# A change to a kernel

A Trainium2 kernel in Tile. Each change is traced through the code before it is run; then its result is given, and at the end why.

## The inputs

From the reference program:

~~~python
D_MODEL = 1024
BATCH = 1
SEQ = 1024
DEPTH = 1
GLA_HEADS = 4
GLA_DK = 64
GLA_DV = 128
GLA_RANK = 16
GLA_TAU = 16.0
GLA_CHUNK = 64
SGU_GROUPS = 4
SGU_DC = 128
SGU_CHUNK = 128
D_FF = 4 * D_MODEL
EPS = 1e-6
GLA_QK = GLA_HEADS * GLA_DK
GLA_V = GLA_HEADS * GLA_DV
SGU_W = SGU_GROUPS * SGU_DC
D_MIX = GLA_V + SGU_W
IN_SIZES = (GLA_QK, GLA_QK, GLA_V, GLA_V, GLA_RANK, GLA_RANK, SGU_W, SGU_W)
D_IN = GLA_QK * 2 + GLA_V * 2 + GLA_RANK * 2 + SGU_W * 2
SPLIT_POINTS = (GLA_QK, 2 * GLA_QK, 2 * GLA_QK + GLA_V, 2 * GLA_QK + 2 * GLA_V,
                2 * GLA_QK + 2 * GLA_V + GLA_RANK, 2 * GLA_QK + 2 * GLA_V + 2 * GLA_RANK,
                2 * GLA_QK + 2 * GLA_V + 2 * GLA_RANK + SGU_W)
_first_inputs = first_inputs
_narrow_inputs = first_inputs
D_MIX_2 = 2 * D_MODEL
D_SSM = D_MIX_2 // 2
SSM_HEAD_DIM = 64
SSM_HEADS = D_SSM // SSM_HEAD_DIM
SSM_GROUPS = 2
SSM_HEADS_PER_GROUP = SSM_HEADS // SSM_GROUPS
D_STATE = 128
D_CONV = 5
CHUNK = 128
def setup_inputs(seed=0):
    out = dict(first_inputs(seed))
    for name, value in second_inputs(seed + 1).items():
        if name != "x":
            out[name + "_2"] = value
    for name, value in third_inputs(seed + 2).items():
        if name != "x":
            out[name + "_3"] = value
    return out
def setup_inputs(seed=0):
    import zlib
    import numpy as np
    out = dict(_drawn_inputs(seed))
    spreads = {}
    factors = {}
    for name, (base, spread) in spreads.items():
        noise = np.random.default_rng([zlib.crc32(name.encode()), seed]).standard_normal(out[name].shape)
        drawn = base * np.exp(spread * noise) if base else spread * noise
        out[name] = __import__('jax').numpy.asarray(drawn.astype(out[name].dtype))
    for name, factor in factors.items():
        out[name] = (out[name] * factor).astype(out[name].dtype)
    return out
~~~

## The kernel

This version passes the check below. Parts that the changes do not touch are left out, as marked.

~~~python
import math
from contextlib import ExitStack
import numpy as np
import concourse.bass as bass
import concourse.tile as tile
from concourse import mybir
from concourse._compat import with_exitstack
from concourse.masks import make_identity
F32 = mybir.dt.float32
F32R = mybir.dt.float32r
BF16 = mybir.dt.bfloat16
U8 = mybir.dt.uint8
I32 = mybir.dt.int32
AF = mybir.ActivationFunctionType
OP = mybir.AluOpType
AX = mybir.AxisListType
PSUM = bass.MemoryType.PSUM
DRAM = bass.MemoryType.DRAM
S = 1024
NT = 8
ROW_BUFS = 34
LOW = 2000
A = 3
MAN = ('PE', 'DVE', 'Activation', 'Pool')
PCOLS = {}
_n = 0
for _name, _w in (
    ("nm", 8), ("ba", 4), ("glag", 4), ("sgug", 4), ("nmlp", 8),
    ("leg", 8), ("leb", 8), ("cw2", 60), ("cb2", 12), ("subln", 1), ("ssg", 8),
    ("ln3", 8), ("cw3", 248), ("cb3", 8), ("cng", 8), ("cnb", 8), ("bpw", 8), ("lb", 16),
    ("on", 8), ("peg", 8),
):
    PCOLS[_name] = (_n, _w)
    _n += _w
NPCOL = _n
class Kern:
    def __init__(self, ctx, tc, a):
# ... lines 38 to 41 left out
        self.cst = e(tc.tile_pool(name="cst", bufs=1))
        self.big = e(tc.tile_pool(name="big", bufs=2))
        self.rows = e(tc.tile_pool(name="rows", bufs=ROW_BUFS))
        self.sm = e(tc.tile_pool(name="sm", bufs=2))
        self.ps = e(tc.tile_pool(name="ps", bufs=2, space=PSUM))
        self.dr = e(tc.tile_pool(name="dr", bufs=1, space=DRAM))
        c = self.cst
        self.pv = c.tile([128, NPCOL], F32, name="pv")
        self.ident = c.tile([128, 128], F32, name="ident")
        make_identity(nc, self.ident)
    def consts(self):
        self.nc.sync.dma_start(self.pv, self.a["params"])
    def row(self, dt=F32, name="r", shape=(128, 1024)):
        return self.rows.tile(list(shape), dt, name=name, tag="row")
    def mm(self, shape=(128, 1024)):
        return self.ps.tile(list(shape), F32, name="mm", tag="mm")
    def tp(self, shape=(128, 4, 128)):
        return self.ps.tile(list(shape), F32, name="tp", tag="tp")
    def ax(self, shape=(128, 4, 128)):
        return self.ps.tile(list(shape), F32, name="ax", tag="ax")
    def small(self, shape, name, dt=F32, bufs=2):
        return self.sm.tile(list(shape), dt, name=name, tag=name, bufs=bufs)
    def p(self, name, i=0, n=1):
        o, w = PCOLS[name]
        return self.pv[:, o + i:o + i + n]
    def dram(self, name, shape, dt=F32):
        return self.dr.tile(list(shape), dt, name=name, tag=name)
    def bcast_row(self, name, n, off=0, dst=None):
        src = self.a[name]
        if dst is None:
            dst = self.row(name="bc_" + name)[:, :n]
        self.nc.sync.dma_start(dst, bass.AP(tensor=src.tensor, offset=src.offset + off, ap=[[0, 128], [1, n]]))
        return dst
    def weights(self, src, shape):
        nc = self.nc
        low = nc.gpsimd if self.pool_low else nc.vector
        raw = self.big.tile([128, 2048], F32, name="wraw", tag="wraw")
        nc.sync.dma_start(raw, src)
        hi = self.big.tile([128, 2048], F32R, name="whi", tag="whi")
        lo = self.big.tile([128, 2048], F32R, name="wlo", tag="wlo")
        for s in (slice(0, 1024), slice(1024, 2048)):
            nc.scalar.copy(hi[:, s], raw[:, s])
            low.tensor_sub(lo[:, s], raw[:, s], hi[:, s].bitcast(F32))
        v = lambda t: t.rearrange("p (k c) -> p k c", k=shape[0])
        return v(hi), v(lo)
    def mm3(self, out, lhs, rhs, first=True, last=True):
        t = self.nc.tensor
        t.matmul(out, lhs[0], rhs[0], start=first, stop=False)
        t.matmul(out, lhs[0], rhs[1], start=False, stop=False)
        t.matmul(out, lhs[1], rhs[0], start=False, stop=last)
    def proj_t(self, w, j, hT, m=128):
        out = self.mm((m, 1024))
        nk = len(hT)
        for h in range(2):
            for k in range(nk):
                s = slice(h * 512, h * 512 + 512)
                c = slice(j * m, j * m + m)
                self.mm3(out[:, s], (w[0][:, k, c], w[1][:, k, c]), (hT[k][0][:, s], hT[k][1][:, s]),
                         k == 0, k == nk - 1)
        return out
    def proj_t2(self, w, hT, mid=None):
        out = [self.mm(), self.mm()]
        for h in range(2):
            if h and mid:
                mid()
            s = slice(h * 512, h * 512 + 512)
            for j in range(2):
                c = slice(j * 128, j * 128 + 128)
                for k in range(8):
                    self.mm3(out[j][:, s], (w[0][:, k, c], w[1][:, k, c]), (hT[k][0][:, s], hT[k][1][:, s]), k == 0, k == 7)
        return out
    def proj_n(self, w, hT, toks, n, out=None):
        if out is None:
            out = self.mm((128, len(toks), n))
        nk = len(hT)
        for i, t in enumerate(toks):
            s = slice(t * 128, t * 128 + 128)
            for k in range(nk):
                self.mm3(out[:, i], (hT[k][0][:, s], hT[k][1][:, s]), (w[0][:, k], w[1][:, k]),
                         k == 0, k == nk - 1)
        return out
    def split(self, src, name="h", pool=False):
        hi, lo = self.row(F32R, name + "h"), self.row(F32R, name + "l")
        self.nc.scalar.copy(hi, src)
        (self.nc.gpsimd if pool else self.nc.vector).tensor_sub(lo, src, hi.bitcast(F32))
        return hi, lo
    def rsqrt(self, ssq, shape, scale, eps, name="rs"):
        nc = self.nc
        if len(shape) > 2:
            r = self.row(name=name, shape=[128, 3] + shape[1:])
            v, y, t = r[:, 0], r[:, 1], r[:, 2]
        else:
            v, y, t = (self.small(shape, name + x) for x in "vyt")
        k, d = 0.703952253, 1.0 + 3.1e-7
        nc.vector.tensor_scalar(v, ssq, scale, eps, op0=OP.mult, op1=OP.add)
        nc.vector.tensor_scalar(y.bitcast(I32), v.bitcast(I32), 1, None, op0=OP.logical_shift_right)
        nc.vector.tensor_scalar(y.bitcast(I32), y.bitcast(I32), -1, 0x5F1FFFF9, op0=OP.mult, op1=OP.add)
        for c, e in ((-1.0, 2.38924456), (-0.5 * k ** 3 * d, 1.5 * k * d)):
            nc.vector.tensor_mul(t, y, y)
            nc.vector.scalar_tensor_tensor(t, t, c, v, op0=OP.mult, op1=OP.mult)
            nc.vector.scalar_tensor_tensor(y, t, e, y, op0=OP.add, op1=OP.mult)
        return y
    def rms_rows(self, X, t0, eps, out=None, n=2):
        rs = self.rms_stats(X, t0, eps, n)
        for i in range(n):
            self.nc.vector.tensor_scalar((out or X)[t0 + i], X[t0 + i], rs[:, i:i + 1], None, op0=OP.mult)
    def rms_stats(self, X, t0, eps, n=2):
        ssq = self.small([128, n], f"ssq{n}r", bufs=4)
        for i in range(n):
            self.nc.scalar.activation(self.sm.tile([128, 1024], BF16, name="junk", tag="cb"), X[t0 + i], AF.Square, accum_out=ssq[:, i:i + 1])
        return self.rsqrt(ssq, [128, n], 1.0 / 1024, eps, f"rs{n}r")
    def ln_stats(self, X, t0, eps, sums):
        m = self.small([128, 2], "lnm", bufs=4)
        self.nc.vector.tensor_scalar(m, sums, -1.0 / 1024, None, op0=OP.mult)
        ssq = self.small([128, 2], "ssq2r", bufs=4)
        for i in range(2):
            self.nc.scalar.activation(self.sm.tile([128, 1024], BF16, name="junk", tag="cb"), X[t0 + i], AF.Square, bias=m[:, i:i + 1], accum_out=ssq[:, i:i + 1])
        return m, self.rsqrt(ssq, [128, 2], 1.0 / 1024, eps, "rs2r")
    def new_hT(self):
        return [(self.row(F32R, "hTh"), self.row(F32R, "hTl")) for _ in range(8)]
# ... lines 162 to 180 left out
    def load_rows(self, src, ts=range(8)):
        X = []
        for t in ts:
            r = self.row(name="X")
            self.nc.sync.dma_start(r, src[t * 128:t * 128 + 128])
            X.append(r)
        return X
    def out_add(self, X, mixT, wname, g0, banks=False):
# ... lines 189 to 194 left out
                        self.proj_n(w, mixT, (t,), 512, p)
                        x = X[t][:, c * 512:c * 512 + 512]
                        self.nc.vector.tensor_add(x, p[:, 0], x)
                    continue
                p = self.proj_n(w, mixT, (t0, t0 + 1), 512)
                for i in range(2):
                    x = X[t0 + i][:, c * 512:c * 512 + 512]
                    self.nc.vector.tensor_add(x, p[:, i], x)
    def out_last(self, X, mixT, wname, done, pre, sums=None):
        w = [self.weights(self.a[wname + "_l"][i], (2, 1024)) for i in range(2)]
        for ts, ks in ((range(4), range(4)), (range(4, 8), range(2)), (range(4, 8), range(2, 4))):
            for t in ts:
                p = self.mm()
                for c in range(2):
                    s = slice(c * 512, c * 512 + 512)
                    for k in ks:
                        m = mixT[k]
                        tc = slice(t * 128, t * 128 + 128)
                        self.mm3(p[:, s], (m[0][:, tc], m[1][:, tc]), (w[k // 2][0][:, k % 2, s], w[k // 2][1][:, k % 2, s]),
                                 k == ks[0], k == ks[-1])
                if ks[-1] == 3 and sums is not None:
                    self.nc.vector.scalar_tensor_tensor(X[t], p, 0.0, X[t], op0=OP.add, op1=OP.add, accum_out=sums[:, t:t + 1])
                else:
                    self.nc.vector.tensor_add(X[t], p, X[t])
                if ks[-1] == 3:
                    with self.tc.high_priority():
                        done(t)
            if ks[-1] == 1:
                self.first = pre()
    def mix_load(self, d, k0):
        out = []
        for k in range(4):
            r = self.row(name="mixr")
            self.nc.sync.dma_start(r, d[k0 + k])
            out.append(r)
        return out
    def mix_rows(self, d, k0):
        return [self.split(r, "mx") for r in self.mix_load(d, k0)]
    def gate2(self, p, out):
        t = self.row(name="gt")
        self.nc.scalar.activation(t, p, AF.Tanh, scale=0.5)
        self.nc.vector.scalar_tensor_tensor(out, t, 1.0, p, op0=OP.add, op1=OP.mult)
def block(f):
    def g(K, X):
        with K.tc.tile_pool(name=f.__name__, bufs=1) as K.blk:
            return f(K, X)
    return g
@block
def block1(K, X):
    nc, a = K.nc, K.a
    hT = K.new_hT()
    mixd = K.dram("mixd1", [8, 128, 1024])
    gated = K.dram("gated1", [4, 128, 1024])
    kd, qd = K.dram("kd1", [4, 64, 1024]), K.dram("qd1", [4, 64, 1024])
    vd = K.dram("vd1", [4, 128, 8, 128])
    X, wv = [], []
    for g in range(2):
        X += K.load_rows(a["x"], range(4 * g, 4 * g + 4))
        if not g:
            K.consts()
        wv.append(K.weights(a["w_in1"][8 + g], (8, 256)))
    for q in range(2):
        for t0 in (4 * q, 4 * q + 2):
            K.rms_rows(X, t0, 1e-6)
        K.turn(hT, q, X, "nm")
        for g in range(2):
            p = K.proj_n(wv[g], hT, range(q * 4, q * 4 + 4), 256)
            r = K.row(name="v", shape=(128, 4, 2, 128))
            nc.scalar.copy(r.rearrange("p a b c -> p (a b c)"), p.rearrange("p a b -> p (a b)"))
            for j in range(2):
                nc.sync.dma_start(vd[2 * g + j][:, q * 4:q * 4 + 4], r[:, :, j])
    waf = K.blk.tile([128, 8, 32], F32, name="waf")
    nc.sync.dma_start(waf, a["w_a1"])
    wah, wal = (K.blk.tile([128, 8, 32], F32R, name=n) for n in ("wah", "wal"))
    nc.scalar.copy(wah, waf)
    nc.vector.tensor_sub(wal, waf, wah.bitcast(F32))
    p = K.proj_t((wah, wal), 0, hT, 32)
    aT = K.blk.tile([32, 1024], F32, name="aT")
    nc.scalar.copy(aT, p)
    w2 = K.blk.tile([32, 4, 128], F32, name="w2a")
    nc.gpsimd.memset(w2, 0.0)
    nc.sync.dma_start(w2[0:16, :, 0:64], a["w_a2f"])
    nc.sync.dma_start(w2[16:32, :, 64:128], a["w_a2b"])
    scm = K.blk.tile([128, 1024], BF16, name="scm")
    nc.gpsimd.memset(scm, 1.0)
    scm3 = scm.rearrange("p (n c) -> p n c", c=64)
    nc.gpsimd.memset(scm3[0:64, :, 0:1], 0.0)
    nc.gpsimd.memset(scm3[64:128, :, 63:64], 0.0)
    jp = K.row(name="jp", shape=(128, 128))
    nc.gpsimd.iota(jp, pattern=[[1, 128]], base=0, channel_multiplier=-1, allow_small_or_imprecise_dtypes=True)
    mk = K.blk.tile([128, 2, 128], U8, name="mk1")
    nc.vector.tensor_scalar(mk[:, 0], jp, 0.0, None, op0=OP.is_ge)
    nc.vector.tensor_scalar(mk[:, 1], jp, 0.0, None, op0=OP.is_lt)
    nc.vector.memset(mk[0:64, 0, 64:128], 0)
    nc.vector.memset(mk[64:128, 1, 0:64], 0)
    hg = K.small([128, 4], "hglag", bufs=1)
    nc.vector.tensor_scalar(hg, K.p("glag", 0, 4), 0.5, None, op0=OP.mult)
    for dst, gi, sc in ((kd, 6, 1.0), (qd, 7, 0.125)):
        w = K.weights(a["w_in1"][gi], (8, 256))
        for j in range(2):
            p = K.proj_t(w, j, hT)
            r = K.row(name="kq")
            nc.scalar.activation(r, p, AF.Copy, scale=sc)
            nc.sync.dma_start(dst[2 * j:2 * j + 2].rearrange("h d t -> (h d) t"), r)
    v3 = lambda t: t.rearrange("p (n c) -> p n c", c=64)
    def decays(h):
        e, m = K.row(name="le"), K.row(name="lm")
        for s in range(2):
            sl = slice(s * 512, s * 512 + 512)
            p = K.ax((128, 512))
            nc.tensor.matmul(p, w2[:, h], aT[:, sl], start=True, stop=True)
            nc.scalar.activation(e[:, sl], p, AF.Abs, bias=K.p("ba", h))
            nc.vector.tensor_scalar(m[:, sl], p, K.p("ba", h), 0.0, op0=OP.add, op1=OP.min)
        nc.scalar.activation(e, e, AF.Exp, scale=-1.0)
        nc.scalar.activation(e, e, AF.Ln, bias=1.0)
        nc.vector.tensor_sub(m, m, e)
        c = K.row(name="cum")
        nc.vector.tensor_tensor_scan(c[0:64], scm[0:64], m[0:64], 0.0, op0=OP.mult, op1=OP.add)
        nc.vector.tensor_tensor_scan(c[64:128, ::-1], scm[64:128, ::-1], m[64:128, ::-1], 0.0, op0=OP.mult, op1=OP.add)
        return c
    def gla_load(h):
        kk, qq, V = K.row(name="kk"), K.row(name="qq"), K.row(name="V", shape=(128, 8, 128))
        for u in range(2):
            nc.sync.dma_start(kk[64 * u:64 * u + 64], kd[h])
            nc.sync.dma_start(qq[64 * u:64 * u + 64], qd[h])
        nc.sync.dma_start(V, vd[h])
        return kk, qq, V
    def gla_prep(c, kk, qq):
        c3 = v3(c)
        cm, cl, dec = (K.small([128, 16], n) for n in ("cm", "cl", "dec"))
        nc.vector.tensor_copy(cm[0:64], c3[0:64, :, 32])
        nc.vector.tensor_copy(cm[64:128], c3[64:128, :, 31])
        nc.vector.tensor_copy(cl[0:64], c3[0:64, :, 63])
        nc.vector.tensor_copy(cl[64:128], c3[64:128, :, 0])
        nc.scalar.activation(dec, cl, AF.Exp, scale=1.0 / 16)
        qi, ki, kl = (K.row(name=n) for n in ("qi", "ki", "kl"))
        nc.vector.tensor_tensor(v3(kl), c3, cl[:, :, None].to_broadcast([128, 16, 64]), op=OP.subtract)
        nc.scalar.activation(kl, kl, AF.Exp, scale=-1.0 / 16)
        nc.vector.tensor_mul(kl, kl, kk)
        nc.vector.tensor_tensor(v3(qi), c3, cm[:, :, None].to_broadcast([128, 16, 64]), op=OP.subtract)
        nc.scalar.activation(ki, qi, AF.Exp, scale=-1.0 / 16)
        nc.vector.tensor_mul(ki, ki, kk)
        nc.scalar.activation(qi, qi, AF.Exp, scale=1.0 / 16)
        nc.vector.tensor_mul(qi, qi, qq)
        nc.scalar.activation(c, c, AF.Exp, scale=1.0 / 16)
        nc.gpsimd.tensor_mul(c, c, qq)
        return dec, qi, ki, kl
    def gla(h, qb, V, dec, qi, ki, kl):
        kn = K.row(name="kn", shape=(128, 8, 128))
        for half in range(2):
            p = K.tp()
            for i in range(4):
                t = half * 4 + i
                nc.tensor.transpose(p[:, i], kl[:, t * 128:t * 128 + 128], K.ident)
            nc.scalar.copy(kn[:, half * 4:half * 4 + 4], p)
        kv = [K.row(name="kv", shape=(128, 8, 128)) for _ in range(2)]
        for q in range(2):
            for u in range(2):
                p = K.ax()
                pr = slice(64 * u, 64 * u + 64)
                for i in range(4):
                    t = q * 4 + i
                    nc.tensor.matmul(p[:, i], kn[pr, t], V[pr, t], start=True, stop=True)
                nc.scalar.copy(kv[q][:, u::2], p)
        AT = K.row(name="AT", shape=(128, 8, 128))
        nc.gpsimd.memset(AT, 0.0)
        for half in range(2):
            for dr in range(2):
                p = K.ax()
                for i in range(4):
                    s = slice((half * 4 + i) * 128, (half * 4 + i) * 128 + 128)
                    pr = slice(64 * dr, 64 * dr + 64)
                    nc.tensor.matmul(p[:, i], ki[pr, s], qi[pr, s], start=True, stop=True)
                nc.vector.copy_predicated(AT[:, half * 4:half * 4 + 4], mk[:, dr:dr + 1].to_broadcast([128, 4, 128]), p)
        Si = [K.row(name="Si", shape=(128, 8, 128)) for _ in range(2)]
        at = lambda L, n: L[n // 8][:, n % 8]
        nc.gpsimd.memset(at(Si, 0)[0:64], 0.0)
        nc.gpsimd.memset(at(Si, 15)[64:128], 0.0)
        for n in range(15):
            f, b = slice(0, 64), slice(64, 128)
            m = 15 - n
            nc.vector.scalar_tensor_tensor(at(Si, n + 1)[f], at(Si, n)[f], dec[f, n:n + 1], at(kv, n)[f], op0=OP.mult, op1=OP.add)
            nc.vector.scalar_tensor_tensor(at(Si, m - 1)[b], at(Si, m)[b], dec[b, m:m + 1], at(kv, m)[b], op0=OP.mult, op1=OP.add)
        on = K.row(name="on", shape=(128, 8, 128))
        for half in range(2):
            p = K.ax()
            for i in range(4):
                t = half * 4 + i
                nc.tensor.matmul(p[:, i], AT[:, t], V[:, t], start=True, stop=False, skip_group_check=True)
                for u in range(2):
                    n = 2 * t + u
                    nc.tensor.matmul(p[64 * u:64 * u + 64, i], qb[:, n * 64:n * 64 + 64], at(Si, n), start=False, stop=True, skip_group_check=True)
            nc.scalar.copy(on[:, half * 4:half * 4 + 4], p)
        sq = K.row(name="osq", shape=(128, 8, 128))
        nc.gpsimd.tensor_mul(sq, on, on)
        ssq = K.small([128, 8], "ssq8")
        nc.vector.tensor_reduce(ssq, sq, axis=AX.X, op=OP.add)
        rs = K.rsqrt(ssq, [128, 8], 1.0 / 128, 1e-6, "rs8")
        nc.vector.tensor_tensor(on, on, rs[:, :, None].to_broadcast([128, 8, 128]), op=OP.mult)
        return on
    def gla_out(h, on):
        gt = K.row(name="gl")
        nc.sync.dma_start(gt, gated[h])
        for half in range(2):
            p = K.tp()
            for i in range(4):
                nc.tensor.transpose(p[:, i], on[:, half * 4 + i], K.ident)
            s = slice(half * 512, half * 512 + 512)
            nc.vector.scalar_tensor_tensor(gt[:, s], p.rearrange("p a b -> p (a b)"), hg[:, h:h + 1], gt[:, s], op0=OP.mult, op1=OP.mult)
        return gt
    def gates(g):
        w = K.weights(a["w_in1"][4 + g], (8, 256))
        for j in range(2):
            p = K.proj_t(w, j, hT)
            r = K.row(name="g1")
            K.gate2(p, r)
            nc.sync.dma_start(gated[2 * g + j], r)
    wsT = K.blk.tile([128, 4, 128], F32, name="wsT")
    nc.sync.dma_start(wsT, a["wsT"])
    bsB = K.blk.tile([128, 4, 128], F32, name="bsB")
    K.bcast_row("bs", 512, dst=bsB.rearrange("p a b -> p (a b)"))
    sv = [K.row(name="sv", shape=(128, 2, 512)) for _ in range(4)]
    def sgu_v(g):
        w = K.weights(a["w_in1"][g], (8, 256))
        for q in range(2):
            p = K.proj_n(w, hT, range(q * 4, q * 4 + 4), 256)
            for i in range(2):
                nc.scalar.activation(sv[q * 2 + i][:, :, g * 256:g * 256 + 256], p[:, 2 * i:2 * i + 2], AF.Gelu)
    def sgu_norm():
        for r in range(4):
            f = sv[r].rearrange("p a (g c) -> p (a g) c", g=4)
            sq = K.row(name="svsq", shape=(128, 8, 128))
            nc.gpsimd.tensor_mul(sq, f, f)
            ssq = K.small([128, 8], "ssq8")
            nc.vector.tensor_reduce(ssq, sq, axis=AX.X, op=OP.add)
            rs = K.rsqrt(ssq, [128, 8], 1.0 / 128, 1e-6, "rs8")
            nc.vector.tensor_tensor(f, f, rs[:, :, None].to_broadcast([128, 8, 128]), op=OP.mult)
    def sgu(n):
        w = K.weights(a["w_in1"][2 + n], (8, 256))
        for j in range(2):
            g = 2 * n + j
            p = K.proj_t(w, j, hT)
            su = K.row(name="su")
            nc.scalar.activation(su, p, AF.Gelu)
            mx = K.row(name="sgu")
            for h in range(2):
                p = K.ax()
                for i in range(4):
                    t = h * 4 + i
                    nc.tensor.matmul(p[:, i], sv[t // 2][:, t % 2, g * 128:g * 128 + 128], wsT[:, g], start=True, stop=True)
                o = mx[:, h * 512:h * 512 + 512]
                nc.vector.scalar_tensor_tensor(o.rearrange("p (a b) -> p a b", a=4), p, K.p("sgug", g),
                                               bsB[:, g:g + 1].to_broadcast([128, 4, 128]), op0=OP.mult, op1=OP.add)
            nc.gpsimd.tensor_mul(mx, mx, su)
            nc.sync.dma_start(mixd[4 + g], mx)
    C, L, o, mix = [None] * 4, [None] * 4, [None] * 4, []
    def start(h):
        C[h] = decays(h)
        L[h] = gla_load(h)
    def run(h):
        P = gla_prep(C[h], *L[h][:2])
        o[h] = gla(h, C[h], L[h][2], *P)
        C[h] = L[h] = None
    def end(h):
        mix.append(gla_out(h, o[h]))
        o[h] = None
    start(0)
    gates(0)
    run(0)
    start(1)
    sgu_v(0)
    end(0)
    run(1)
    start(2)
    sgu_v(1)
    sgu_norm()
    end(1)
    run(2)
    gates(1)
    start(3)
    end(2)
    sgu(0)
    run(3)
    sgu(1)
    X = K.load_rows(a["x"])
    end(3)
    K.out_add(X, [K.split(m, "mx") for m in mix], "w_out1", 0)
    mix = K.mix_rows(mixd, 4)
    xn = {}
    def done(t):
        if t == 5:
            K.turn(hT, 0, [xn[i] for i in range(4)], "nmlp")
        if t % 2:
            for i in (t - 1, t):
                xn[i] = K.row(name="xn")
            K.rms_rows(X, t - 1, 1e-6, xn)
    def mlp1(u):
        return K.weights(a["w_mlp1"][u], (8, 256))
    del hT
    hT = K.new_hT()
    K.out_last(X, mix, "w_out1", done, lambda: mlp1(0))
    K.dbg("x_mix", X)
    del mix
    for g in range(8):
        h1 = []
        for u in range(2):
            w = mlp1(2 * g + u) if g + u else K.first
            first = K.proj_t2(w, hT, lambda: K.turn(hT, 1, [xn.pop(i, None) for i in range(8)], "nmlp")) if g + u == 0 else None
            for j in range(2):
                p = first[j] if first else K.proj_t(w, j, hT)
                r, s = K.row(name="mr"), K.row(name="ms")
                hi, lo = K.row(F32R, "m1h"), K.row(F32R, "m1l")
                nc.scalar.activation(r, p, AF.Relu)
                nc.vector.scalar_tensor_tensor(s, p, 0.0, r, op0=OP.max, op1=OP.mult)
                nc.scalar.activation(hi, r, AF.Square)
                nc.vector.tensor_sub(lo, s, hi.bitcast(F32))
                h1.append((hi, lo))
        if g < 7:
            K.out_add(X, h1, "w_mlp2", g, banks=True)
    del hT
    return X, h1
ALPHA = 2.0 ** 0.25
LAM_INIT = 0.8 - 0.6 * math.exp(0.0)
def token_sums(K, sq, ones):
    p = K.ax((128, 8, 1))
    for t in range(8):
        K.nc.tensor.matmul(p[:, t], sq[:, t * 128:t * 128 + 128], ones[:, 0:1], start=True, stop=True)
    return p[:, :, 0]
def spread(K, f, hf):
    p = K.ax()
    for j in range(4):
        K.nc.tensor.matmul(p[:, j], f[:, hf * 4 + j:hf * 4 + j + 1].to_broadcast([128, 128]), K.ident, start=True, stop=True)
    return p.rearrange("p a b -> p (a b)")
@block
def block2(K, X):
    nc, a = K.nc, K.a
    X, h1 = X
    hd = K.dram("hd", [8, 128, 1024])
    gB = K.bcast_row("final_norm_g", 1024)
    gA, bA = K.bcast_row("ln_emb_g", 1024), K.bcast_row("ln_emb_b", 1024)
    nc.gpsimd.tensor_scalar(gA, gA, ALPHA, None, op0=OP.mult)
    nc.gpsimd.tensor_scalar(bA, bA, ALPHA, None, op0=OP.mult)
    sums = K.blk.tile([128, 8], F32, name="sums")
    hT = K.new_hT()
    def done(t):
        if t == 5:
            K.turn(hT, 0, X, "leg", "leb")
        if t % 2:
            rs = K.rms_stats(X, t - 1, 1e-6)
            for i in range(2):
                x = X[t - 1 + i]
                nc.vector.scalar_tensor_tensor(x, x, rs[:, i:i + 1], gB, op0=OP.mult, op1=OP.mult, accum_out=sums[:, t - 1 + i:t + i])
            m, rs = K.ln_stats(X, t - 1, 1e-5, sums[:, t - 1:t + 1])
            for i in range(2):
                x = X[t - 1 + i]
                nc.vector.tensor_scalar(x, x, m[:, i:i + 1], rs[:, i:i + 1], op0=OP.add, op1=OP.mult)
    K.out_last(X, h1, "w_mlp2", done, lambda: K.weights(a["w_xbc"][4], (8, 256)))
    del h1
    def second():
        K.turn(hT, 1, X, "leg", "leb")
        for t in range(8):
            nc.gpsimd.tensor_mul(X[t], X[t], gA)
            nc.gpsimd.tensor_add(X[t], X[t], bA)
            nc.sync.dma_start(hd[t], X[t])
    xd = K.dram("xd", [8, 128, 1024])
    cwh = K.blk.tile([128, 72], F32, name="cwh")
    nc.vector.tensor_scalar(cwh[:, 0:60], K.p("cw2", 0, 60), 0.5, None, op0=OP.mult)
    nc.vector.tensor_scalar(cwh[:, 60:72], K.p("cb2", 0, 12), 0.5, None, op0=OP.mult)
    BT, CT, xT = [], [], []
    BN = [K.row(name="BN", shape=(128, 4, 2, 128)) for _ in range(2)]
    for g in (4, 5, 0, 1, 2, 3):
        w = K.weights(a["w_xbc"][g], (8, 256)) if g != 4 else K.first
        first = K.proj_t2(w, hT, second) if g == 4 else None
        for j in range(2):
            blk = 2 * g + j
            p = first[j] if first else K.proj_t(w, j, hT)
            wc = lambda i: cwh[:, blk * 5 + i:blk * 5 + i + 1]
            r = K.row(name="cv")
            nc.scalar.activation(r, p, AF.Identity, scale=wc(2), bias=cwh[:, 60 + blk:61 + blk])
            for i, o in ((0, -2), (1, -1), (3, 1), (4, 2)):
                dst = slice(max(0, -o), 1024 - max(0, o))
                src = slice(max(0, o), 1024 - max(0, -o))
                nc.vector.scalar_tensor_tensor(r[:, dst], p[:, src], wc(i), r[:, dst], op0=OP.mult, op1=OP.add)
            t = K.row(name="cvt")
            nc.scalar.activation(t, r, AF.Tanh)
            nc.vector.scalar_tensor_tensor(r, t, 1.0, r, op0=OP.add, op1=OP.mult)
            (BT if blk in (8, 9) else CT if blk > 9 else xT).append(r)
        if g == 4:
            for c2 in range(4):
                p = K.tp((128, 2, 2, 128))
                for u in range(2):
                    c = 2 * c2 + u
                    for gg in range(2):
                        nc.tensor.transpose(p[:, u, gg], BT[gg][:, c * 128:c * 128 + 128], K.ident)
                nc.scalar.copy(BN[c2 // 2][:, (c2 % 2) * 2:(c2 % 2) * 2 + 2], p)
        if g in (1, 3):
            for c2 in range(4):
                xr = K.row(name="xnat", shape=(128, 2, 512))
                for u in range(2):
                    c = 2 * c2 + u
                    p = K.tp()
                    for b in range(4):
                        nc.tensor.transpose(p[:, b], xT[b][:, c * 128:c * 128 + 128], K.ident)
                    nc.scalar.copy(xr[:, u], p.rearrange("p a b -> p (a b)"))
                    nc.sync.dma_start(xd[c][:, (g // 2) * 512:(g // 2) * 512 + 512], xr[:, u])
            xT = []
    bn = lambda c, g: BN[c // 4][:, c % 4, g]
    sb = lambda n: K.blk.tile([128, 8, 32], F32, name=n)
    dt, acs, dec, wst, eac = sb("dt"), sb("acs"), sb("dec"), sb("wst"), sb("eac")
    waf = K.blk.tile([128, 8, 32], F32, name="waf")
    nc.sync.dma_start(waf, a["w_dt"])
    wah, wal = (K.blk.tile([128, 8, 32], F32R, name=n) for n in ("wah", "wal"))
    nc.scalar.copy(wah, waf)
    nc.vector.tensor_sub(wal, waf, wah.bitcast(F32))
    p = K.proj_t((wah, wal), 0, hT, 32)
    dtT = K.row(name="dtT")
    nc.scalar.copy(dtT[0:32], p)
    p = K.ax((128, 8, 32))
    for t in range(8):
        nc.tensor.transpose(p[:, t], dtT[0:32, t * 128:t * 128 + 128], K.ident[0:32, 0:32])
    pb = K.blk.tile([128, 32 + 32 + 16], F32, name="pb")
    K.bcast_row("dt_bias", 32, dst=pb[:, 0:32])
    K.bcast_row("A_log", 32, dst=pb[:, 32:64])
    K.bcast_row("D_skip", 16, dst=pb[:, 64:80])
    f2 = lambda n: K.row(name=n, shape=(128, 8, 32))
    u, q2, s2 = f2("dtu"), f2("dtq"), f2("dts")
    nc.vector.tensor_tensor(dt, p, pb[:, None, 0:32].to_broadcast([128, 8, 32]), op=OP.add)
    nc.scalar.activation(u, dt, AF.Abs)
    nc.scalar.activation(u, u, AF.Exp, scale=-1.0)
    nc.vector.tensor_scalar(q2, u, 2.0, None, op0=OP.add)
    nc.vector.reciprocal(q2, q2)
    nc.vector.tensor_mul(u, u, q2)
    nc.vector.tensor_mul(q2, u, u)
    nc.vector.tensor_scalar(s2, q2, 1.0 / 19, None, op0=OP.mult)
    for n in range(8, 0, -1):
        nc.vector.scalar_tensor_tensor(s2, s2, 1.0 / (2 * n + 1), q2, op0=OP.add, op1=OP.mult)
    nc.vector.scalar_tensor_tensor(s2, s2, 1.0, u, op0=OP.add, op1=OP.mult)
    nc.vector.tensor_scalar(dt, dt, 0.0, None, op0=OP.max)
    nc.vector.scalar_tensor_tensor(dt, s2, 2.0, dt, op0=OP.mult, op1=OP.add)
    nc.scalar.activation(pb[:, 32:64], pb[:, 32:64], AF.Exp)
    nc.vector.tensor_scalar(pb[:, 32:64], pb[:, 32:64], -1.0, None, op0=OP.mult)
    dta = f2("dta")
    nc.vector.tensor_tensor(dta, dt, pb[:, None, 32:64].to_broadcast([128, 8, 32]), op=OP.mult)
    jp = K.row(name="jp", shape=(128, 128))
    nc.gpsimd.iota(jp, pattern=[[1, 128]], base=0, channel_multiplier=-1, allow_small_or_imprecise_dtypes=True)
    tri = K.blk.tile([128, 2, 128], F32, name="tri")
    nc.vector.tensor_scalar(tri[:, 0], jp, 0.0, None, op0=OP.is_ge)
    nc.vector.tensor_scalar(tri[:, 1], jp, 0.0, None, op0=OP.is_le)
    ones = K.blk.tile([128, 128], F32, name="ones")
    nc.gpsimd.memset(ones, 1.0)
    p = K.ax((128, 8, 32))
    for d in range(2):
        nc.tensor.matmul(p[:, :, d * 16:d * 16 + 16], tri[:, d], dta[:, :, d * 16:d * 16 + 16], start=True, stop=True)
    nc.vector.tensor_copy(acs, p)
    p = K.ax((128, 8, 32))
    nc.tensor.matmul(p, ones, dta, start=True, stop=True)
    nc.scalar.activation(dec, p, AF.Exp)
    nc.vector.tensor_tensor(wst, p, acs, op=OP.subtract)
    nc.scalar.activation(wst, wst, AF.Exp)
    nc.vector.tensor_mul(wst, wst, dt)
    nc.scalar.activation(eac, acs, AF.Exp)
    acsT = K.row(name="acsT")
    for h in range(2):
        p = K.tp()
        for i in range(4):
            nc.tensor.transpose(p[:32, i], acs[:, h * 4 + i], K.ident)
        nc.scalar.copy(acsT[:32, h * 512:h * 512 + 512], p[:32].rearrange("p a b -> p (a b)"))
    acsd = K.dram("acsd", [32, 1024])
    nc.sync.dma_start(acsd, acsT[:32])
    std = [K.dram(f"std{d}", [8, 128, 1024]) for d in range(2)]
    hv = lambda r: r.rearrange("p (h e) -> p h e", h=16)
    bc16 = lambda v, c, d: v[:, c, d * 16:d * 16 + 16][:, :, None].to_broadcast([128, 16, 64])
    st = [None, None]
    def state_step(n):
        for d in range(2):
            c = n if d == 0 else 7 - n
            x = K.row(name="x1")
            nc.sync.dma_start(x, xd[c])
            nc.gpsimd.tensor_tensor(hv(x), hv(x), bc16(wst, c, d), op=OP.mult)
            s = K.row(name="st")
            if n:
                nc.vector.tensor_tensor(hv(s), hv(st[d]), bc16(dec, c, d), op=OP.mult)
            for g in range(2):
                gs = slice(g * 512, g * 512 + 512)
# ... lines 679 to 686 left out
    sg = K.blk.tile([128, 1], F32, name="sgl")
# ... lines 688 to 690 left out
    lam = K.blk.tile([128, 2], F32, name="lam")
# ... lines 692 to 694 left out
    nlam = K.blk.tile([128, 1], F32, name="nlam")
    nc.vector.scalar_tensor_tensor(nlam, lam[:, 1:2], -LAM_INIT, lam[:, 0:1], op0=OP.add, op1=OP.subtract)
    dist = K.blk.tile([128, 1920], mybir.dt.float16, name="dist")
# ... lines 698 to 705 left out
    def z_group(g):
        w = K.weights(a["w_z"][g], (8, 256))
        for q in range(2):
            p = K.proj_n(w, hT, range(q * 4, q * 4 + 4), 256)
            r = K.row(name="z", shape=(128, 4, 256))
            K.gate2(p.rearrange("p a b -> p (a b)"), r.rearrange("p a b -> p (a b)"))
            nc.sync.dma_start(zd[q * 4:q * 4 + 4].rearrange("t p c -> p t c")[:, :, g * 256:g * 256 + 256], r)
# ... lines 713 to 742 left out
    ssg = K.blk.tile([128, 8], F32, name="ssg")
    nc.vector.tensor_scalar(ssg, K.p("ssg", 0, 8), 0.5, None, op0=OP.mult)
    def ssd_chunk(c):
# ... lines 746 to 756 left out
        for d in range(2):
            xx = K.row(name="xdt")
            nc.gpsimd.tensor_tensor(hv(xx), hv(x), bc16(dt, c, d), op=OP.mult)
            xw.append(xx)
        y = x
        nc.gpsimd.tensor_tensor(hv(y), hv(x), pb[:, 64:80][:, :, None].to_broadcast([128, 16, 64]), op=OP.mult)
# ... lines 763 to 775 left out
        for g in range(2):
            M = []
            for d in range(2):
                R = K.row(name="R", shape=(128, 8, 128))
# ... lines 780 to 785 left out
                nc.vector.tensor_tensor(R, R, cb[:, d, g:g + 1].to_broadcast([128, 8, 128]), op=OP.mult)
                M.append(R)
            p = K.ax((128, 512))
            for j in range(8):
# ... lines 790 to 814 left out
    def load_ops(h):
        out, raw, parts = [], [], []
        def loads():
            for r in range(2):
                if h:
                    t = K.big.tile([128, 2, 1024], F32, name="qk", tag="wlo")
                    f = [t[:, 0], t[:, 1]]
                else:
                    f = [K.row(name="qk") for _ in range(2)]
                for i, d in enumerate((qd, kd)):
                    for u in range(2):
                        nc.sync.dma_start(f[i][64 * u:64 * u + 64], d[h][64 * r:64 * r + 64])
                raw.append(f)
        def query(r):
            q = K.row(F32R, "Q")
            nc.scalar.copy(q, raw[r][0])
            nc.gpsimd.tensor_sub(q[64:128], raw[r][0][64:128], q[64:128].bitcast(F32))
            out.append((q,))
        def key(r):
            out[r] += K.split(raw[r][1], "K", pool=True)
        def value():
            v = K.row(name="vv", shape=(128, 8, 128))
            nc.sync.dma_start(v, vd[h])
            out.append(v)
        return out, [loads] + [lambda g=g, r=r: g(r) for r in range(2) for g in (query, key)] + [value]
    for c in range(8):
# ... lines 841 to 849 left out
    def scores(i, r):
        h, qt = divmod(i, 8)
        q, kh, kl = ops[h][r]
        p = K.mm()
        ql = q[:, qt * 128:qt * 128 + 128]
        for s in range(2):
            ks = slice(s * 512, s * 512 + 512)
            nc.tensor.matmul(p[:, ks], ql, kh[:, ks], start=True, stop=False)
            nc.tensor.matmul(p[:, ks], ql, kl[:, ks], start=False, stop=True)
        S[i, r] = p
    def least(i, r):
        h, qt = divmod(i, 8)
        p = S.pop((i, r))
        e = K.row(name="sc")
        mn = K.small([128, 1], f"mn{r}", bufs=4)
        nc.vector.tensor_tensor_reduce(e, p, dist[:, 896 - qt * 128:1920 - qt * 128], scale=2.0 ** -(h + 1), scalar=3.0e38,
                                       op0=OP.add, op1=OP.min, accum_out=mn)
        E.setdefault(i, []).append((e, mn))
    def exps(i, r):
        h, qt = divmod(i, 8)
        e, mn = E[i][r]
        nc.scalar.activation(e, e, AF.Exp, scale=-1.0, bias=mn, accum_out=Zs[h][:, qt, r:r + 1])
    def combine(i):
        h, qt = divmod(i, 8)
        e0, e1 = (x[0] for x in E.pop(i))
        Z = K.small([128, 1], "Z", bufs=4)
        nc.vector.reciprocal(Z, Zs[h][:, qt, 1:2])
# ... lines 877 to 887 left out
    def turn(i, s):
        if i % 2 == 0 and s == 0:
            wT[i // 2] = K.big.tile([128, 8, 256], F32, name="wT", tag="whi")
        p = K.tp()
        for b in range(4):
            kt = s * 4 + b
            nc.tensor.transpose(p[:, b], W[i][:, kt * 128:kt * 128 + 128], K.ident)
        if s:
            del W[i]
        nc.scalar.copy(wT[i // 2][:, s * 4:s * 4 + 4, i % 2 * 128:i % 2 * 128 + 128], p)
    def values(n, s):
        h = n // 4
        if s == 0:
            pv[n] = K.ax((128, 256))
        for kt in range(s * 4, s * 4 + 4):
            nc.tensor.matmul(pv[n], ops[h][2][:, kt], wT[n][:, kt], start=kt == 0, stop=kt == 7)
        if s:
            if n % 4 == 0:
                oT[h] = K.row(name="oT")
            nc.scalar.copy(oT[h][:, n % 4 * 256:n % 4 * 256 + 256], pv.pop(n))
            del wT[n]
    def head_end(h):
        zr = K.small([128, 8], "zr")
        nc.vector.reciprocal(zr, Zs[h][:, :, 0])
        o = oT.pop(h)
        sq = K.row(name="osq")
        nc.scalar.activation(sq, o, AF.Square)
        gt = K.row(name="ga")
        nc.sync.dma_start(gt, gd[h])
        yield
        p = token_sums(K, sq, ones)
# ... lines 919 to 925 left out
        for hf in range(2):
# ... lines 927 to 929 left out
            nc.vector.tensor_tensor(o[:, s], p, o[:, s], op=OP.mult)
        nc.gpsimd.tensor_mul(o, o, gt)
        nc.sync.dma_start(mixd[8 + h], o)
    W, Zs, oT, E, S, wT, pv, ends, mix = {}, {}, {}, {}, {}, {}, {}, [], []
    with K.tc.manual_schedule(engines={getattr(mybir.EngineType, e) for e in MAN}):
        scores(0, 0)
        for i in range(64 + A + 12):
            if i == 58:
                X = K.load_rows(hd.rearrange("t p c -> (t p) c"))
            if i == 64:
                mix0 = K.mix_load(mixd, 0)
            if i >= 66 and len(mix) < 4:
                mix.append(K.split(mix0[len(mix)], "mx"))
            live = i < 64
            t = i - A if 0 <= i - A < 64 else None
# ... lines 945 to 967 left out
            if parts:
                parts.pop(0)()
            for g in list(ends):
                if next(g, g) is g:
                    ends.remove(g)
            if (i - 3 - A) % 8 == 7 and 0 <= (i - 3 - A) // 8 < 8:
                h = (i - 3 - A) // 8
                del ops[h]
                ends.append(head_end(h))
    assert not ends
    K.out_add(X, mix, "w_out2", 0)
    for part in (1, 2):
        K.out_add(X, K.mix_rows(mixd, part * 4), "w_out2", part)
    return X, K.mix_rows(mixd, 12)
@block
def block3(K, X):
    nc, a = K.nc, K.a
    X, mix = X
    xd = K.dram("xd3", [8, 128, 1024])
    yd, cgd, hgd = (K.dram(n, [8, 128, 1024]) for n in ("yd3", "cgd3", "hgd3"))
    mixd = K.dram("mixd3", [8, 128, 1024])
    gB, bB = K.bcast_row("ln_g2", 1024), K.bcast_row("ln_b2", 1024)
    sums = K.blk.tile([128, 8], F32, name="sums3")
    hT = K.new_hT()
    def done(t):
        if t == 5:
            K.turn(hT, 0, X, "ln3")
        if t % 2:
            m, rs = K.ln_stats(X, t - 1, 1e-5, sums[:, t - 1:t + 1])
            for i in range(2):
                x = X[t - 1 + i]
                nc.vector.scalar_tensor_tensor(x, x, m[:, i:i + 1], gB, op0=OP.add, op1=OP.mult)
                nc.vector.scalar_tensor_tensor(x, x, rs[:, i:i + 1], bB, op0=OP.mult, op1=OP.add)
                nc.sync.dma_start(xd[t - 1 + i], x)
            K.rms_rows(X, t - 1, 1e-6)
    K.out_last(X, mix, "w_out2", done, lambda: K.weights(a["w_c"][0], (8, 256)), sums)
    del mix
    lbt = K.blk.tile([128, 4, 8], F32, name="lbt")
    l0, l1 = K.p("lb", 0, 8), K.p("lb", 8, 8)
# ... lines 1007 to 1014 left out
    ong = K.blk.tile([128, 8], F32, name="ong")
    nc.vector.tensor_scalar(ong, K.p("on", 0, 8), 0.25, None, op0=OP.mult)
    ctr = K.blk.tile([128, 128], F32, name="ctr")
    nc.vector.tensor_scalar(ctr, K.ident, 1.0 / 128, None, op0=OP.subtract)
    ones = K.blk.tile([128, 32], F32, name="ones3")
    nc.gpsimd.memset(ones, 1.0)
    lvm = K.blk.tile([128, 6, 512], U8, name="lvm")
    def level_masks():
        jx, js, jt = (K.row(name=n, shape=(128, 512)) for n in ("jx", "js", "jt"))
        for l in range(6):
            m = 1 << l
            nb = 64 // m
            nc.gpsimd.iota(jx.rearrange("p (a b c) -> p a b c", a=8, b=nb), pattern=[[0, 8], [2 * m, nb], [0, m]], base=0,
                           channel_multiplier=-1, allow_small_or_imprecise_dtypes=True)
            nc.vector.tensor_scalar(js, jx, 0.0, None, op0=OP.is_le)
            nc.vector.tensor_scalar(jt, jx, float(-m), None, op0=OP.is_gt)
            nc.vector.tensor_tensor(lvm[:, l], js, jt, op=OP.mult)
# ... lines 1032 to 1039 left out
        with K.tc.high_priority(offset=-LOW):
# ... lines 1041 to 1061 left out
    def gate_group(name, g, dst):
        w = K.weights(a[name][g], (8, 256))
        for j in range(2):
            p = K.proj_t(w, j, hT)
            r = K.row(name="g3")
            K.gate2(p, r)
            nc.sync.dma_start(dst[2 * g + j], r)
    def hgrn_v(g, w=None, qs=(0, 1)):
        w = w or K.weights(a["w_hi"][g], (8, 256))
        V = [K.row(name="v3", shape=(128, 4, 2, 128)) for q in qs]
        for q in qs:
            p = K.proj_n(w, hT, range(q * 4, q * 4 + 4), 256)
            nc.scalar.copy(V[q - qs[0]].rearrange("p a b c -> p (a b c)"), p.rearrange("p a b -> p (a b)"))
        return V
    def hgrn(h, V):
# ... lines 1077 to 1082 left out
        F, k, G = K.row(name="F"), K.row(name="k3"), K.row(name="G")
# ... lines 1084 to 1087 left out
        AT = K.row(name="AT3", shape=(128, 8, 128))
# ... lines 1089 to 1133 left out
        for n in range(1, 15):
            nc.vector.scalar_tensor_tensor(at(kv, n), at(kv, n - 1), F[:, n * 64 + 63:n * 64 + 64], at(kv, n), op0=OP.mult, op1=OP.add)
        on = K.row(name="on3", shape=(128, 8, 128))
        for half in range(2):
            p = K.ax()
            for i in range(4):
                t = half * 4 + i
                nc.tensor.matmul(p[:, i], AT[:, t], vt(t), start=True, stop=False, skip_group_check=True)
                for u in range(2):
                    n = 2 * t + u
                    if n:
                        nc.tensor.matmul(p[64 * u:64 * u + 64, i], q[:, n * 64:n * 64 + 64], at(kv, n - 1), start=False, stop=True, skip_group_check=True)
            nc.scalar.copy(on[:, half * 4:half * 4 + 4], p)
        sq = K.row(name="sq3", shape=(128, 8, 128))
        nc.gpsimd.tensor_mul(sq, on, on)
        ssq = K.small([128, 8], "ssq8")
        nc.vector.tensor_reduce(ssq, sq, axis=AX.X, op=OP.add)
        rs = K.rsqrt(ssq, [128, 8], 0.25 / 128, 1e-6, "rs8")
        nc.vector.tensor_tensor(on, on, rs[:, :, None].to_broadcast([128, 8, 128]), op=OP.mult)
        gt = K.row(name="gl3")
        nc.sync.dma_start(gt, hgd[h])
        mx = K.row(name="mx3")
        for half in range(2):
            p = K.tp()
            for i in range(4):
                nc.tensor.transpose(p[:, i], on[:, half * 4 + i], K.ident)
            s = slice(half * 512, half * 512 + 512)
            nc.vector.scalar_tensor_tensor(mx[:, s], p.rearrange("p a b -> p (a b)"), ong[:, h:h + 1], gt[:, s], op0=OP.mult, op1=OP.mult)
        nc.sync.dma_start(mixd[h], mx)
    V = [K.row(name="v3", shape=(128, 4, 2, 128))]
    def mid():
        w = K.weights(a["w_hi"][0], (8, 256))
        for i in range(2):
            p = K.ax((128, 2, 256))
            K.proj_n(w, hT, (2 * i, 2 * i + 1), 256, p)
            nc.scalar.copy(V[0][:, 2 * i:2 * i + 2].rearrange("p a b c -> p (a b c)"), p.rearrange("p a b -> p (a b)"))
        K.turn(hT, 1, X, "ln3")
        V.append(w)
    for g in range(4):
        y0 = conv_in(2 * g, None if g else mid)
        V = hgrn_v(g) if g else V[:1] + hgrn_v(0, V[1], (1,))
# ... lines 1175 to 1186 left out
    for j in range(8):
        r = K.row(name="yr")
        nc.sync.dma_start(r, yd[j])
        yT.append(K.split(r, "y"))
    X = []
    mixT = []
    for t in range(8):
        r = K.row(name="X")
        nc.sync.dma_start(r, xd[t])
        X.append(r)
    for g in range(4):
        w = K.weights(a["w_pw2"][g], (8, 256))
        for j in range(2):
            b = 2 * g + j
            p = K.proj_t(w, j, yT)
            r, gt = K.row(name="pw"), K.row(name="pwg")
            nc.sync.dma_start(gt, cgd[b])
            nc.scalar.activation(r, p, AF.Identity, scale=0.5, bias=K.p("bpw", b))
            nc.vector.scalar_tensor_tensor(r, r, 0.5, gt, op0=OP.mult, op1=OP.mult)
            nc.sync.dma_start(yd[b], r)
    for part in range(3):
        K.out_add(X, K.mix_rows(yd if part < 2 else mixd, (part % 2) * 4), "w_out3", part)
    mix = K.mix_rows(mixd, 4)
    del hT, yT, mixT
    hT = K.new_hT()
    xn = {}
    def done(t):
        if t == 5:
            K.turn(hT, 0, [xn[i] for i in range(4)], "peg")
        if t % 2:
            for i in (t - 1, t):
                xn[i] = K.row(name="xn")
            K.rms_rows(X, t - 1, 1e-6, xn)
    def pg(g):
        return K.weights(a["w_pg"][g], (8, 256))
    K.out_last(X, mix, "w_out3", done, lambda: pg(0))
    del mix
    wp, pT = [], []
    def gate(w, q):
        s = K.row(name="pgs", shape=(128, 4, 256))
        nc.scalar.activation(s, K.proj_n(w, hT, range(q * 4, q * 4 + 4), 256), AF.Sigmoid)
        return s
    def embed(p, t, cs):
        for k in range(2):
            K.mm3(p, (pT[k][0][:, t * 128:t * 128 + 128], pT[k][1][:, t * 128:t * 128 + 128]),
                  (wp[k][0][:, cs], wp[k][1][:, cs]), k == 0, k == 1)
    def add(s, g, q):
        cs = slice(g * 256, g * 256 + 256)
        p = K.mm((128, 4, 256))
        for i in range(4):
            embed(p[:, i], q * 4 + i, cs)
        nc.vector.tensor_mul(s, p, s)
        for i in range(4):
            x = X[q * 4 + i][:, cs]
            nc.gpsimd.tensor_add(x, x, s[:, i])
    w = [K.first, pg(1)]
    s = [gate(w[g], 0) for g in range(2)]
    K.turn(hT, 1, [xn.pop(i, None) for i in range(8)], "peg")
    for l, src in ((wp, "w_pp"), (pT, "pT")):
        r = K.big.tile([128, 2, 1024], F32, name="wpp", tag="wraw")
        nc.sync.dma_start(r, a[src].rearrange("k p c -> p k c"))
        for k in range(2):
            l.append(K.split(r[:, k], src))
    for g in range(2):
        add(s[g], g, 0)
# ... lines 1252 to 1255 left out
    gB = K.bcast_row("final_g3", 1024, dst=K.big.tile([128, 1024], F32, name="gB3", tag="wraw"))
# ... lines 1257 to 1273 left out
def _cols(w, order, n=256):
    w = w.reshape(8, 128, w.shape[-1])
    return np.ascontiguousarray(np.stack([w[:, :, c:c + n].transpose(1, 0, 2).reshape(128, 8 * n) for c in order]))
def _rows4(w):
    g = w.shape[0] // 512
    w = w.reshape(g, 4, 128, 2, 512)
    return np.ascontiguousarray(w.transpose(0, 3, 2, 1, 4).reshape(g, 2, 128, 2048))
def _rows2(w):
    return np.ascontiguousarray(w.reshape(2, 2, 128, 1024).transpose(0, 2, 1, 3).reshape(2, 128, 2048))
def _kcol(v):
    return v.reshape(-1, 128).T
def layout(i):
# ... lines 1286 to 1332 left out
    pc = {
# ... lines 1334 to 1345 left out
        "lb": np.concatenate([_kcol(i["lb_logits_3"][0]), _kcol(i["lb_logits_3"][1])], 1),
        "on": _kcol(i["onorm_g_3"][0]), "peg": _kcol(i["pe_norm_g_3"][0]),
    }
    o["params"] = np.ascontiguousarray(np.concatenate([pc[n] for n in PCOLS], 1))
    return o
@with_exitstack
def tile_three_blocks(ctx, tc, a):
    K = Kern(ctx, tc, a)
    K.dbg = lambda name, X: None
    X = block1(K, None)
    X = block2(K, X)
    block3(K, X)
def kernel(**inputs):
# ... lines 1359 to 1362 left out
    for name, v in layout(inputs).items():
        v = np.ascontiguousarray(v)
        arrays[f"in_{name}_dram"] = v
        a[name] = nc.dram_tensor(f"in_{name}_dram", v.shape, mybir.dt.from_np(v.dtype), kind="ExternalInput").ap()
    a["out"] = nc.dram_tensor("out_0_dram", (S, 1024), F32, kind="ExternalOutput").ap()
# ... lines 1368 to 1372 left out
~~~

## The check

Each version is built for the chip and then run in the instruction-level simulator with its race detector on. The run must end, and the outputs must be finite and agree with the reference within bounds. A version can fail by a data race, a semaphore race, a deadlock, NaN or inf, wrong values, a read of memory that it has not written, or a refusal by the build. The simulator fills memory that was never written with NaN and refuses most reads of bytes that still belong to an earlier tile. Tile gives a tile its slot at its first write; tiles of one tag take their slots in the order in which the code first writes them, while other ready work may be reordered; a deadlock over slots is found when the kernel is built. The race detector takes semaphore waits and drains, with what follows from them, as order. Queue order serves between TensorE's matmuls and transposes, except in the row-tile case below; on another engine it does not order a compute instruction's write after an earlier compute instruction's read, whatever the distance. It also counts as data races, when nothing orders them, two engines on one PSUM bank and 32-partition quadrant, reads included; two matmuls from different row tiles of one tiling mode into one bank and quadrant; and two Pool instructions in which different Q7 cores both read or both write the same 16 partitions, the cores being counted from each operand's start partition. A wait on an engine's compute instruction covers its earlier compute instructions. Most reads of SBUF or PSUM bytes last written under another tensor's name are refused, padding included.

## Change 1, to the kernel above

~~~diff
--- before.py
+++ after.py
@@ -392,9 +392,7 @@
         rs = K.rsqrt(ssq, [128, 8], 1.0 / 128, 1e-6, "rs8")
         nc.vector.tensor_tensor(on, on, rs[:, :, None].to_broadcast([128, 8, 128]), op=OP.mult)
         return on
-    def gla_out(h, on):
-        gt = K.row(name="gl")
-        nc.sync.dma_start(gt, gated[h])
+    def gla_out(h, on, gt):
         for half in range(2):
             p = K.tp()
             for i in range(4):
@@ -447,34 +445,46 @@
                                                bsB[:, g:g + 1].to_broadcast([128, 4, 128]), op0=OP.mult, op1=OP.add)
             nc.gpsimd.tensor_mul(mx, mx, su)
             nc.sync.dma_start(mixd[4 + g], mx)
-    C, L, o, mix = [None] * 4, [None] * 4, [None] * 4, []
-    def start(h):
+    C, L, o, mix, G = [None] * 4, [None] * 4, [None] * 4, [], []
+    def decay(h):
         C[h] = decays(h)
+    def load(h):
         L[h] = gla_load(h)
     def run(h):
         P = gla_prep(C[h], *L[h][:2])
         o[h] = gla(h, C[h], L[h][2], *P)
         C[h] = L[h] = None
     def end(h):
-        mix.append(gla_out(h, o[h]))
+        mix.append(gla_out(h, o[h], G.pop()))
         o[h] = None
-    start(0)
+    def gate_load(h):
+        G.append(K.row(name="gl"))
+        nc.sync.dma_start(G[-1], gated[h])
+    decay(0)
+    load(0)
+    decay(1)
     gates(0)
     run(0)
-    start(1)
+    load(1)
     sgu_v(0)
+    gate_load(0)
     end(0)
+    decay(2)
     run(1)
-    start(2)
+    load(2)
     sgu_v(1)
     sgu_norm()
+    gate_load(1)
     end(1)
     run(2)
     gates(1)
-    start(3)
+    decay(3)
+    load(3)
+    gate_load(2)
     end(2)
     sgu(0)
     run(3)
+    gate_load(3)
     sgu(1)
     X = K.load_rows(a["x"])
     end(3)
~~~

### Trace

1. The diff, in order.
- `gla_out(h, on, gt)`: the row tile `gl` and its DMA from `gated[h]` leave the function, and `gt` becomes a parameter.
- State: the list `G` joins `C, L, o, mix`.
- `start` is split into `decay(h)` (rows `le`, `lm`, `cum`; PSUM tag `ax`) and `load(h)` (rows `kk`, `qq`, `V`).
- `end(h)` passes `G.pop()`. `gate_load(h)` creates the `gl` row and loads `gated[h]`.
- Schedule: `decay(1)` moves before `gates(0)`, and `decay(2)` before `run(1)`. Loads keep their places, and `decay(3)`, `load(3)` stay where `start(3)` was. `gate_load(0..2)` sit just before `end(0..2)`, while `gate_load(3)` sits before `sgu(1)`.
- Touched: tag `row` (34 slots), tag `ax` (2 slots), DRAM tile `gated1`. No shape changes.

2. Does each `G.pop()` return the right head's tile? The call order is gate_load(0), end(0); gate_load(1), end(1); gate_load(2), end(2); gate_load(3), sgu(1), load_rows, end(3). The list never holds more than one entry, so `pop()` returns heads 0, 1, 2, 3 in turn. `hg[:, h:h + 1]` uses the same h. `run` uses `L[h][:2]`, `C[h]` and `L[h][2]`, all filled before each call: decay(1) and load(1) before run(1), decay(2) and load(2)...

3. That last item needs checking: `load(2)` stands after `run(1)` and before `run(2)`, and `decay(2)` stands before `run(1)`. Both precede `run(2)`. For head 3, `decay(3)` and `load(3)` precede `run(3)`. For head 1, `decay(1)` is early and `load(1)` follows `run(0)`, before `run(1)`. Every head finds both entries. `run(h)` clears only its own index, so `C[1]` survives `run(0)` and `C[2]` survives `run(1)`.

4. Is `gated[h]` written before each load? `gates(g)` writes `gated[2 * g + j]`: `gates(0)` writes 0 and 1, `gates(1)` writes 2 and 3. Loads 0 and 1 follow `gates(0)`. `gates(1)` comes after `run(2)` and before `gate_load(2)`, and `gate_load(3)` is later still. Two DMAs are not ordered by sharing a queue, per the Trainium skill's DMA page, but `gated` is a Tile DRAM tile. The write `nc.sync.dma_start(gated[2 * g + j], r)` and the read `nc.sync.dma_start(G[-1], gated[h])` name the same slice, so a tracked read-after-write wait stands between them.

5. Are the inputs of the early `decay(1)` and `decay(2)` present? `decays` reads `w2[:, h]`, `aT`, `scm` and `K.p("ba", h)`. All four h of `w2` are filled by the memset plus two DMAs before the first call, `aT` is copied in full, and `scm` has its three memsets. None is rewritten later. The bias columns come from `params`, with four columns for `ba`. No operand is new to its engine: matmul to PSUM, activation from PSUM, scan SBUF to SBUF.

6. Does another head overwrite the early `cum`? `c = K.row(name="cum")` takes its own slot in tag `row`. `gla_prep` reads it and rewrites it in place with `nc.scalar.activation(c, c, AF.Exp...)` and `nc.gpsimd.tensor_mul(c, c, qq)`, then `gla` reads it as `qb`. Its slot is held until those accesses end. The scans write partitions 0-63 and 64-127, all 1024 columns each, so no byte stays unwritten. Between `decay(1)` and `run(1)` nothing else names `C[1]`.

7. Can the longer lives exhaust the 34 row slots? Slots go in first-write order, and a slot frees when all its accesses finish.
- `run(0)`: hT 16, c0, c1, kk, qq, V = 21. qi, ki, kl make 24. After the prep kk and qq end: 22. kn 23, kl ends 22, kv x2 24, kn ends 23, AT 24, qi and ki end 22, Si x2 24, on 25, sq 26.
- Beside that, `sv` is created early in Python but its first write is in `sgu_v(0)`, after `run(0)`, so it adds nothing there.

8. `run(1)` is the place where the change adds a row to a full phase. Base: hT 16, sv 4, gl0 1 (kept in `mix`), c1, c2, V = 24. With kk and qq it is 26, and with qi, ki, kl 29. After the prep 27; kn 28, minus kl 27; kv x2 29, minus kn 28; AT 29, minus qi and ki 27; Si x2 29; on 30; sq 31. Three slots remain. A count that lets nothing end within `gla_prep` and `gla` would add kk, qq, kl, kn, qi, ki, but their last readers (`ki`'s product, `nc.gpsimd.tensor_mul(c, c, qq)`, the transposes, the `kv` matmuls, the AT matmuls) need only tiles already written, so none waits on a later row.

9. `run(2)`: c3 is not yet made. Base hT 16, sv 4, gl0, gl1, c2, V = 24, the same as step 8, so 31 again. At `decay(3)`: hT 16, sv 4, gl 2, on2, le, lm, c3 = 26. `load(3)` and `gate_load(2)` bring it to 28 once le and lm end; `end(2)` then ends on2. `run(3)`: base 16 + 4 + 3 + c3 + V = 25, peak 32 at sq.

10. `gate_load(3)` now precedes `sgu(1)`: hT 16, sv 4, gl0-2, on3, the new gl = 25. `sgu(1)` adds su and mx, 27, twice at most 29. For `X = K.load_rows(a["x"])`, hT and sv have had their last reads in `sgu(1)`, which needs no X row. Eight X rows then join 4 gl and on3. `end(3)` takes no row of its own now, since its `gt` exists. A wait cycle over rows finds no place here.

11. Could the PSUM tags cycle? `decays` takes one `ax` tile at a time, each drained by the Abs activation and `m`'s tensor_scalar. Both write e and m rows; e was first written earlier in code than m, and neither needs a later `ax`. Moving two such pairs ahead of `gates(0)` (tag `mm`) or ahead of `run(1)` keeps each `ax` tile closed before the next is needed. The two readers on one bank, ScalarE and VectorE, could collide as the Trainium skill's PSUM page warns; Tile serializes same-bank pairs of two engines within a tensor, so the pair is ordered wherever it stands.

12. Tag counts in `sm`: `cm`, `cl`, `dec` have two buffers and are made in `gla_prep`, whose order over h is unchanged. `decays` takes none. The `big` tags are taken by `weights` in an unchanged order.

13. Is `G` or `gt` shadowing something? In `block1` the printed lines use no other `G`, and block3's `G` is local to `hgrn`. `gla_out`'s remaining body reads `gt[:, s]` and returns `gt`; all 1024 columns come from the DMA and both halves are updated. `mix` receives four entries in head order 0 to 3. The interior of `turn` and `out_add` is left out, but neither receives anything new.

14. Weighing: the arithmetic per element is unchanged. Only issue places move, and no read precedes its writer. The riskiest new access is the `cum` tile of head 1 or 2 living through another head's whole run, with a row peak of 31 in `run(1)` against 34 slots, closed by `ROW_BUFS = 34` and the single-use tile from `c = K.row(name="cum")`. The early read of `gated[3]` is closed by `gates(1)` standing ahead of it. The forecast is that the version passes.

Verdict before the run: it passes the check (chance of passing: 93 in 100).

### Result

The version passed the check.

## Why change 1 passed

A near version produced NaN or inf:

~~~text
NonfiniteError: gated1_98 has 131072 nan elements, 100%
~~~

From that version to this one:

~~~diff
--- before.py
+++ after.py
@@ -446,5 +446,5 @@
             nc.gpsimd.tensor_mul(mx, mx, su)
             nc.sync.dma_start(mixd[4 + g], mx)
-    C, L, o, mix = [None] * 4, [None] * 4, [None] * 4, []
+    C, L, o, mix, G = [None] * 4, [None] * 4, [None] * 4, [], []
     def decay(h):
         C[h] = decays(h)
@@ -453,10 +453,12 @@
     def run(h):
         P = gla_prep(C[h], *L[h][:2])
-        o[h] = gla(h, C[h], L[h][2], *P), K.row(name="gl")
-        nc.sync.dma_start(o[h][1], gated[h])
+        o[h] = gla(h, C[h], L[h][2], *P)
         C[h] = L[h] = None
     def end(h):
-        mix.append(gla_out(h, *o[h]))
+        mix.append(gla_out(h, o[h], G.pop()))
         o[h] = None
+    def gate_load(h):
+        G.append(K.row(name="gl"))
+        nc.sync.dma_start(G[-1], gated[h])
     decay(0)
     load(0)
@@ -466,4 +468,5 @@
     load(1)
     sgu_v(0)
+    gate_load(0)
     end(0)
     decay(2)
@@ -472,4 +475,5 @@
     sgu_v(1)
     sgu_norm()
+    gate_load(1)
     end(1)
     run(2)
@@ -477,7 +481,9 @@
     decay(3)
     load(3)
+    gate_load(2)
     end(2)
     sgu(0)
     run(3)
+    gate_load(3)
     sgu(1)
     X = K.load_rows(a["x"])
~~~

The easiest break is the read of `gated[2]`. Only `gates(1)` writes `gated[2]` and `gated[3]`, and it stands after `run(2)`. Here the load is its own call, `gate_load(2)`, placed after `gates(1)`, so `nc.sync.dma_start(G[-1], gated[h])` follows the write `nc.sync.dma_start(gated[2 * g + j], r)` in code order. Tile then tracks a read after a write and generates the wait. `gate_load(3)` is later still.

The near version had `nc.sync.dma_start(o[h][1], gated[h])` inside `run(h)`. Heads 0 and 1 were safe, since `gates(0)` precedes `run(0)`; head 3 was safe, since `gates(1)` precedes `run(3)`. For head 2 no write had yet been traced, so there was nothing to wait for, and the slice was read as NaN fill. The message fits: 131072 elements is 128 x 1024, one head's slice of `gated1`, all NaN. It does not print the head; head 2 is what the code order gives.

The rule comes from the code and Tile's dependency tracking: a wait on a writer exists only if the write is traced before the read. The early `cum` rows fit as well: counted in code order, `run(1)` needs at most 29 of 34 row slots.

On a chip. No chip run of this version is shown, and a pass in the simulator leaves that open.

The trace in hindsight. The forecast was right. Step 4 decided it: it places `gates(1)` "after `run(2)` and before `gate_load(2)`", exactly what the near version lacked. Steps 7, 8, 9 and 14 miscount late rows, because `kv` is finished before `on` is written, and `AT`, `Si` and `V` before `sq`. Step 7, "on 25, sq 26": 23 and 19, peak 24. Step 8, "on 30; sq 31": 28 and 24, peak 29. Step 9, "31 again" and "peak 32 at sq": 29 and 30, the latter with `kk`, `qq`, `qi`, `ki`, `kl`. Step 14, "a row peak of 31": 29. All errors overstate the need. The pass settles the slot doubt for the build. No step rested on left-out lines.

To carry over. When a load from a DRAM tile is hoisted or folded into another helper, list for every index which call writes that slice and check that it comes earlier in the code; one head can fail while the others are safe.
